# A change to a kernel

A Trainium2 kernel in Tile for eight cores. Each change is traced through the code before it is run; then its result is given, and at the end why.

## The inputs

From the reference program:

~~~python
D_MODEL = 1024
BATCH = 1
SEQ = 256
DEPTH = 2
HEAD_DIM = 64
N_GROUPS = 4
GROUP_WIDTH = D_MODEL // N_GROUPS
GROUP_HEADS = GROUP_WIDTH // HEAD_DIM
MIX_WIDTH = N_GROUPS * GROUP_WIDTH
IN_COLS = 9 * GROUP_WIDTH
MOBA_BLOCK = 256
MOBA_TOPK = 3
MOBA_QCHUNK = 16
DILATED_CFGS = ((128, 1), (512, 4), (2048, 16))
BAND = 128
CONV_WIDTH = 31
FFN_CONV_WIDTH = 3
D_FF = 2816
N_MEM = 256
ROPE_THETA = 10000.0
EPS = 1e-6
ATTN_SCALE = HEAD_DIM ** -0.5
kernel_name = 'hybrid_moba_dilated_conformer_block'
_drawn_inputs = setup_float32
def setup_float32(seed: int = 0) -> dict:
    key = jax.random.key(0)
    ks = jax.random.split(key, 24)
    f32 = jnp.float32
    def nrm(k, shape, scale):
        return jax.random.normal(k, shape, f32) * scale
    def gain(k, shape):
        return 1.0 + 0.02 * jax.random.normal(k, shape, f32)
    return {
        'x': nrm(ks[0], (BATCH, SEQ, D_MODEL), 1.0),
        'mem': nrm(ks[1], (BATCH, N_MEM, D_MODEL), 1.0),
        'norm_mix': gain(ks[2], (DEPTH, D_MODEL)),
        'w_in': nrm(ks[3], (DEPTH, D_MODEL, IN_COLS), D_MODEL ** -0.5),
        'q_norm_a': gain(ks[4], (DEPTH, HEAD_DIM)),
        'k_norm_a': gain(ks[5], (DEPTH, HEAD_DIM)),
        'q_norm_b': gain(ks[6], (DEPTH, HEAD_DIM)),
        'k_norm_b': gain(ks[7], (DEPTH, HEAD_DIM)),
        'q_norm_m': gain(ks[8], (DEPTH, HEAD_DIM)),
        'k_norm_m': gain(ks[9], (DEPTH, HEAD_DIM)),
        'mem_norm': gain(ks[10], (DEPTH, D_MODEL)),
        'w_mem_kv': nrm(ks[11], (DEPTH, D_MODEL, 2 * GROUP_WIDTH), D_MODEL ** -0.5),
        'conv_w': nrm(ks[12], (DEPTH, CONV_WIDTH, GROUP_WIDTH), CONV_WIDTH ** -0.5),
        'conv_b': nrm(ks[13], (DEPTH, GROUP_WIDTH), 0.02),
        'conv_ln_g': gain(ks[14], (DEPTH, GROUP_WIDTH)),
        'conv_ln_b': nrm(ks[15], (DEPTH, GROUP_WIDTH), 0.02),
        'w_conv_out': nrm(ks[16], (DEPTH, GROUP_WIDTH, GROUP_WIDTH), GROUP_WIDTH ** -0.5),
        'out_norm': gain(ks[17], (DEPTH, MIX_WIDTH)),
        'w_out': nrm(ks[18], (DEPTH, MIX_WIDTH, D_MODEL), MIX_WIDTH ** -0.5),
        'norm_ffn': gain(ks[19], (DEPTH, D_MODEL)),
        'w_up': nrm(ks[20], (DEPTH, D_MODEL, 2 * D_FF), D_MODEL ** -0.5),
        'ffn_conv_w': nrm(ks[21], (DEPTH, FFN_CONV_WIDTH, 2 * D_FF), FFN_CONV_WIDTH ** -0.5),
        'ffn_conv_b': nrm(ks[22], (DEPTH, 2 * D_FF), 0.02),
        'w_down': nrm(ks[23], (DEPTH, D_FF, D_MODEL), D_FF ** -0.5),
    }
def setup_float32(seed=0):
    import zlib
    import numpy as np
    out = dict(_drawn_inputs(seed))
    spreads = {}
    factors = {'q_norm_a': 7.508,
     'k_norm_a': 6.61,
     'q_norm_b': 7.186,
     'k_norm_b': 6.813,
     'q_norm_m': 5.41,
     'k_norm_m': 5.119,
     'mem_norm': 3.676,
     'conv_ln_g': 4.91,
     'conv_ln_b': 5.162,
     'out_norm': 2.747,
     'norm_ffn': 3.852,
     'ffn_conv_b': 3.697}
    for name, (base, spread) in spreads.items():
        noise = np.random.default_rng([zlib.crc32(name.encode()), seed]).standard_normal(out[name].shape)
        drawn = base * np.exp(spread * noise) if base else spread * noise
        out[name] = __import__('jax').numpy.asarray(drawn.astype(out[name].dtype))
    for name, factor in factors.items():
        out[name] = (out[name] * factor).astype(out[name].dtype)
    return out
def setup_inputs():
    return {k: jnp.asarray(v).astype(jnp.bfloat16) for k, v in setup_float32(0).items()}
~~~

## The kernel

This version passes the check below. Parts that the changes do not touch are left out, as marked.

~~~python
import numpy as np
import ml_dtypes
from concourse import mybir
import concourse.bass as bass
AF = mybir.ActivationFunctionType
ALU = mybir.AluOpType
AX = mybir.AxisListType
ET = mybir.EngineType
f32 = mybir.dt.float32
f16 = mybir.dt.float16
bf = mybir.dt.bfloat16
GROUPS = [list(range(8))]
EPS = 1e-6
NEG = -1e30
LNEXP = "natural_log_exp_and_others"
SILU = "silu_and_others"
GAINS = ("q_norm_a", "k_norm_a", "q_norm_b", "k_norm_b", "q_norm_m", "k_norm_m")
CLAMP = -43.0
DIAG = (22, 31)
def input_shard_spec():
    return {"mem": (None, ("core_a", "core_b", "hbm"), None)}
def _tables():
# ... lines 23 to 43 left out
def kernel(tc, ins, outs):
    nc = tc.nc
    V, S, P, T, D = nc.vector, nc.scalar, nc.gpsimd, nc.tensor, nc.sync
# ... lines 47 to 58 left out
    def dma(out, in_, eng=None):
        i = (eng or D).dma_start(out=out, in_=in_)
        for g in gate[0] or ():
            tc.add_manual_dep(i.ins, g.ins.name, mybir.DependencyInfo(mybir.DependencyClass.Sync, mybir.DependencyReason.DATA), reason="order")
        return i
# ... lines 64 to 66 left out
    with tc.sbuf_pool(name="sb", bufs=1) as sb, tc.psum_pool(name="pp", bufs=1) as pp, \
            tc.manual_schedule(engines={ET.PE, ET.DVE, ET.Activation, ET.Pool}):
        cnt = [0]
        def ps(bank, shape, dt=f32):
            cnt[0] += 1
            n = int(np.prod(shape[1:]))
            t = pp.tile([128, 512 if dt == f32 else 1024], dt, name=f"bank{bank}_{cnt[0]}", tag=f"bank{bank}")
            v = t[0 : shape[0], 0:n]
            if len(shape) == 3:
                v = v.rearrange("p (a b) -> p a b", a=shape[1])
            elif len(shape) == 4:
                v = v.rearrange("p (a b c) -> p a b c", a=shape[1], b=shape[2])
            return v
        def st(shape, dt, name):
            cnt[0] += 1
            return sb.tile(shape, dt, name=f"{name}_{cnt[0]}")
        def sc(shape, dt, name, bufs=1):
            cnt[0] += 1
            return sb.tile(shape, dt, name=f"{name}_{cnt[0]}", tag=name, bufs=bufs)
        def bank_group():
            first = []
            def mm(out, lhsT, rhs, stop=False):
                i = T.matmul(out, lhsT, rhs, start=not first, stop=stop, skip_group_check=True)
                first.append(i)
                return i
            return mm
        def bc_mid(ap, k):
            return ap.unsqueeze(1).to_broadcast([ap.shape[0], k, ap.shape[1]])
        def bc_in(ap, n):
            return ap.unsqueeze(2).to_broadcast([ap.shape[0], ap.shape[1], n])
        act = S.activation
# ... lines 98 to 120 left out
        def load_self(l, parts=1, engs=(None, None)):
            n = 8 // parts
            for h in range(parts):
                for j in range(4):
                    src = (selfcol, selfcol + 256, memcol + 2048, selfcol + 512)[j]
                    dma(w4[l][:, n * h : n * h + n, 64 * j : 64 * j + 64],
                        ins["w_in"][l][128 * n * h : 128 * n * (h + 1), bass.ds(src, 64)].rearrange("(k p) c -> p k c", p=128), engs[h])
        def load_kv(l, js=range(2)):
            for j in js:
                dma(wkv[l][:, :, 64 * j : 64 * j + 64],
                    ins["w_mem_kv"][l][:, bass.ds(memcol + 256 * j, 64)].rearrange("(k p) c -> p k c", p=128))
        def load_conv(l, js=range(3)):
            for j in js:
                if j == 2:
                    dma(wco[l][:], ins["w_conv_out"][l].rearrange("(k p) c -> p k c", p=128))
                    continue
                dma(wcv[l][:, 4 * j : 4 * j + 4, :],
                    ins["w_in"][l][512 * j : 512 * j + 512, 1536:2048].rearrange("(k p) c -> p k c", p=128))
        def load_out_conv(l):
            dma(woc[l][:], ins["w_out"][l][512:768, :].rearrange("(k p) c -> p k c", p=128))
        def load_out(l, part):
            w = ins["w_out"][l]
            if part < 2:
                dma(wo[l][0:64, 4 * part : 4 * part + 4, :], w[256 * part : 256 * part + 256, :].rearrange("(k p) c -> p k c", p=64))
            else:
                dma(wo[l][64:128, 0:4, :], w[768:1024, :].rearrange("(k p) c -> p k c", p=64))
        def load_up(l, j):
            dma(wup[l][:, :, 352 * j : 352 * j + 352],
                ins["w_up"][l][:, bass.ds(pid * 352 + 2816 * j, 352)].rearrange("(k p) c -> p k c", p=128))
        def load_fr():
            for gv in range(2):
                c = bass.ds(pid * 352 + 2816 * gv, 352)
                dma(fr[3 * gv : 3 * gv + 3, :, :], ins["ffn_conv_w"][:, :, c].rearrange("l j c -> j l c"))
                dma(fr[6 + gv : 7 + gv, :, :], ins["ffn_conv_b"][:, c].rearrange("(o l) c -> o l c", o=1))
        def load_down(l):
            dma(wdn[l][:, 0:2, :], ins["w_down"][l][bass.ds(pid * 352, 256), :].rearrange("(k p) c -> p k c", p=128))
            dma(wdn[l][0:96, 2, :], ins["w_down"][l][bass.ds(pid * 352 + 256, 96), :])
# ... lines 158 to 164 left out
        on = ins["out_norm"]
# ... lines 166 to 183 left out
            dma(cv[12:16, :, 64:128], on[:, 768:1024].rearrange("l (r p) -> r l p", p=64))
            dma(cv[0:8, :, :], ins["norm_ffn"].rearrange("l (r p) -> r l p", p=128))
            load_out(0, 2)
            load_conv(0, (2,))
            load_out_conv(0)
        ones = st([128, 128], bf, "ones")
        P.memset(ones[:], 2.0 ** -10)
        eps = st([128, 2], f32, "eps")
        P.memset(eps[:, 0:1], EPS)
        P.memset(eps[:, 1:2], EPS / 256)
        eps1, eps256 = eps[:, 0:1], eps[:, 1:2]
        for j, nm in enumerate(GAINS):
            dma(gr[j : j + 1, :, :], ins[nm].rearrange("(o l) d -> o l d", o=1), P)
        dma(pick[:], pick_d[bass.ds(pid // 4, 1)].rearrange("o a b c -> (o a) b c"), P)
        onesh = st([128, 128], f16, "onesh")
        P.memset(onesh[:], 1.0)
        ones18 = st([128, 128], bf, "ones18")
        P.memset(ones18[:], 2.0 ** -18)
        on256 = st([128, 128], bf, "on256")
        P.memset(on256[:], 2.0 ** -8)
        d1 = st([128, 128], bf, "d1")
        P.memset(d1[:], 0.0)
        P.memset(d1[0:64, 0:64], 2.0 ** -8)
        P.memset(d1[64:128, 64:128], 2.0 ** -8)
        NP = 4
        KP = 8 // NP
        hts = {"m": [st([128, KP, 288], f16, f"htm{h}") for h in range(NP)], "f": [st([128, KP, 256], f16, f"htf{h}") for h in range(NP)]}
        for h in range(NP):
            P.memset(hts["m"][h][:, :, 0:32], 0.0)
        msm = st([128, 9, 34], f32, "msm")
        msf = st([128, 256], f32, "msf")
        P.memset(msm[:, 0, :], 1.0)
        ub = [st([128, 258], f16, f"ub{i}") for i in range(6)]
        for i in range(6):
            P.memset(ub[i][:, 0:2], 0.0)
        snd = st([128, 8, 32], f16, "snd")
        P.memset(snd[64:128, :, :], 0.0)
        def hview(key, i):
            t = hts[key][i]
            return t[:, :, 32:288] if key == "m" else t[:]
        def hk(key, k):
            return hview(key, k // KP)[:, k % KP, :]
        def warm(bank, n):
            p = ps(bank, [128, 4, 128])
            for _ in range(n):
                T.matmul(p, ones[:], bc_mid(ones[:], 4), start=True, stop=True)
        def rstd(out, src, bias_ap, scale=1.0):
            act(out, src, AF.Ln, bias=bias_ap, scale=scale)
            act(out, out, AF.Exp, scale=-0.5)
        warm(5, 5)
        ssx = st([128, 2], f32, "ssx")
        junk = sc([128, 8, 4, 32], bf, "part10")
        junk = junk[:].rearrange("p a b c -> p (a b c)")
        junk2 = sc([128, 8, 4, 32], bf, "part11")
        junk2 = junk2[:].rearrange("p a b c -> p (a b c)")
        xmT_p = ps(6, [128, 8, 64], bf)
        xps = [ps(h, [128, 4, 256], bf) for h in range(2)]
        mhT = st([128, 8, 256], f16, "mhT")
        xT = st([128, 8, 32], f32, "xT")
        idf = st([128, 128], f32, "idf")
        mh = [st([128, 8, 32], f16, f"mh{l}") for l in range(2)]
        def gather_mem(l):
            with tc.collective(replica_groups=GROUPS, shared_outs=[mhT[:]], sems=1) as cc:
                inc = cc.remote_dma_broadcast_einops(
                    mhT[:].rearrange("p k (R f) -> p k R f", R=8), mh[l][:], remote_sem=cc.sems[0], repeat="R p k f -> S p k R f")
                cc.wait_inc(cc.sems[0], inc, acquire=[mhT[:]])
        mcol0 = st([128, 2, 2], f32, "mcol0")
        def start_own():
            p = ps(3, [128, 8, 32], bf)
            for k in range(8):
                T.transpose(p[:, k, :], xm[0:32, 128 * k : 128 * k + 128], idb[0:32, 0:32])
            S.copy(xT[:], p)
            P.tensor_copy(idf[:], idb[:])
            P.tensor_tensor(mh[1][:], mr[:], bc_in(gmem[:, 1, :], 32), ALU.mult)
        def start_ms():
            V.tensor_scalar(mcol0[:, 1, :], ssx[:], 2.0 ** -18, None, ALU.mult)
            rstd(mcol0[:, 0, :], mcol0[:, 1, :], eps256)
        def start_msb():
            p = ps(4, [128, 256])
            for t in range(2):
                ids = st([128, 128], f16, f"ids{t}")
                V.tensor_scalar(ids[:], idb[:], mcol0[:, 0, t : t + 1], None, ALU.mult)
                T.matmul(p[:, 128 * t : 128 * t + 128], onesh[:], ids[:], start=True, stop=True)
            return p
        def end_msb(p):
            S.copy(msm[:, 1:9, 0:32], p.rearrange("p (a b) -> p a b", a=8))
        tabA = [st([128, 2, 3, 64], f16, f"tabA{l}") for l in range(2)]
        tabB = [st([128, 2, 2, 64], f16, f"tabB{l}") for l in range(2)]
        Gs = st([128, 4, 2, 64], f32, "Gs")
        cvT = st([128, 2, 86], f32, "cvT")
        fT = st([128, 2, 3, 8], f32, "fT")
        def start_tabs():
            G = ps(7, [128, 4, 2, 64])
            for j in range(4):
                T.matmul(G[:, j, :, :], pick[:, j, :], gr[:], start=True, stop=True)
            def copies():
                S.copy(Gs[:], G)
                for l in range(2):
                    V.tensor_tensor(tabA[l][:, :, 2, :], bc_mid(Gs[:, 2, l, :], 2), bc_mid(Gs[:, 3, l, :], 2), ALU.mult)
            def tabs(l, G, ts=range(2)):
                eng = V if l == 0 else P
                sw = bass.AP(G.tensor, G.offset + 64 * l + 32, [list(G.ap[0]), [128, 2], [-32, 2], [1, 32]])
                for t in ts:
                    eng.tensor_tensor(tabA[l][:, t, 0:2, :], G[:, 0:2, l, :], bc_mid(csT[:, t, 0, :], 2), ALU.mult)
                    cs1 = csT[:, t, 1, :].rearrange("p (h d) -> p h d", h=2)
                    cs1 = cs1.unsqueeze(1).to_broadcast([128, 2, 2, 32])
                    eng.tensor_tensor(tabB[l][:, t, :, :].rearrange("p b (h d) -> p b h d", h=2), sw, cs1, ALU.mult)
            tabs_of.append(lambda l, ts=range(2): tabs(l, Gs[:], ts))
            copies()
        def start_cw():
            p = ps(4, [128, 2, 62], bf)
            for l in range(2):
                T.transpose(p[:, l, :], cw[:, l, :], idb[0:62, 0:62])
            V.tensor_copy(cvT[:, :, 24:86], p)
        def start_cv():
            p = ps(5, [128, 2, 24], bf)
            for l in range(2):
                T.transpose(p[:, l, :], cv[:, l, :], idb[0:24, 0:24])
            V.tensor_copy(cvT[:, :, 8:24], p[:, :, 8:24])
            V.tensor_scalar(cvT[:, :, 0:8], p[:, :, 0:8], 1.0 / 16, None, ALU.mult)
        def start_fr():
            p2 = ps(7, [128, 2, 3, 8], bf)
            for l in range(2):
                for t in range(3):
                    w = min(128, 352 - 128 * t)
                    T.transpose(p2[0:w, l, t, :], fr[:, l, 128 * t : 128 * t + w], idb[0:8, 0:8])
            V.tensor_copy(fT[:, :, 0:2, :], p2[:, :, 0:2, :])
            return V.tensor_copy(fT[0:96, :, 2, :], p2[0:96, :, 2, :])
        dgc = [st([128, 2 * n, 128], f16, f"dgc{l}") for l, n in enumerate(DIAG)]
        def conv_diag(l, a, b, eng):
            eng.tensor_tensor(dgc[l][:, a:b, :], bc_mid(idb[:], b - a), bc_in(cvT[:, l, 24 + a : 24 + b], 128), ALU.mult)
        made = [0, 0]
        def diags(l, n):
            for _ in range(n):
                a, b = made[l], min(made[l] + 4, 2 * DIAG[l])
                if a < b:
                    conv_diag(l, a, b, P)
                made[l] = b
        def diags_v(l, n):
            for _ in range(n):
                a, b = made[l], min(made[l] + 4, 2 * DIAG[l])
                for j in range(a, b):
                    V.tensor_scalar(dgc[l][:, j, :], idb[:], cvT[:, l, 24 + j : 25 + j], None, ALU.mult)
                made[l] = b
        for t in range(2):
            for k in range(8):
# ... lines 330 to 336 left out
        V.tensor_scalar(gmix[:], gp0[:, :, 0:8], 1.0 / 16, None, ALU.mult)
        gmem = st([128, 2, 8], f32, "gmem")
        V.tensor_copy(gmem[:], gp0[:, :, 8:16])
        for k in range(8):
            T.transpose(xmT_p[:, k, 32:64], xm[32:64, 128 * k : 128 * k + 128], idb[32:64, 32:64])
        sq0 = st([128, 8, 32], bf, "sq0")
        def x_out(k):
            V.tensor_scalar(hk("m", 2 * k), xps[0][:, k, :], gmix[:, 0, 2 * k : 2 * k + 1], None, ALU.mult)
            act(hk("m", 2 * k + 1), xps[1][:, k, :], AF.Copy, scale=gmix[:, 0, 2 * k + 1 : 2 * k + 2])
# ... lines 346 to 348 left out
        V.tensor_tensor(sq0[:], raw[:], raw[:], ALU.mult)
        warm(5, 2)
        mp0 = ps(5, [128, 32])
        for k in range(8):
            T.matmul(mp0, ones[:], sq0[:, k, :], start=(k == 0), stop=(k == 7))
        warm(3, 3)
        rm = st([128, 32], f32, "rm")
        mr = sc([128, 8, 32], f32, "rog")
        x_out(1)
        rstd(rm[:], mp0, eps1)
        x_out(2)
        x_out(3)
        start_cw()
        V.tensor_tensor(mr[:], raw[:], bc_mid(rm[:], 8), ALU.mult)
        gate[0] = [V.tensor_tensor(mh[0][:], mr[:], bc_in(gmem[:, 0, :], 32), ALU.mult)]
        diags(0, 1)
        gather_mem(0)
        later_loads()
# ... lines 367 to 370 left out
        C_FFN, C_ON, C_ONC, C_CB, C_LG, C_LB, C_CW = 0, 8, 16, 18, 20, 22, 24
        kmT = [st([64, 256], f16, f"kmT{l}") for l in range(2)]
        vmm = [None, None]
        def mem_steps(l, b0, b1):
            o = {}
            def proj_k():
                o["kt"] = ps(b0, [64, 2, 256])
                for k in range(8):
                    T.matmul(o["kt"][:, 0, :], wkv[l][:, k, 0:64], mhT[:, k, :], start=(k == 0), stop=(k == 7))
            def proj_v():
                o["vp"] = ps(b1, [128, 2, 64])
                for t in range(2):
                    for k in range(8):
                        T.matmul(o["vp"][:, t, :], mhT[:, k, 128 * t : 128 * t + 128], wkv[l][:, k, 64:128], start=(k == 0), stop=(k == 7))
            def stats():
                sq = sc([64, 256], bf, "ksq")
                act(sq[:], o["kt"][:, 0, :], AF.Square)
                T.matmul(o["kt"][:, 1, :], ones[0:64, 0:64], sq[:], start=True, stop=True)
                o["rs"] = sc([64, 256], f32, "krs")
                rstd(o["rs"][:], o["kt"][:, 1, :], eps1[0:64], 16.0)
            def copied():
                vmm[l] = sc([128, 2, 64], f16, "vm")
                S.copy(vmm[l][:], o["vp"])
            def scaled():
                V.tensor_tensor(kmT[l][:], o["kt"][:, 0, :], o["rs"][:], ALU.mult)
            return proj_k, proj_v, stats, copied, scaled
        def mix(l, x, extra=()):
# ... lines 398 to 400 left out
            def a_proj0():
                o["pq"] = [ps(2 + t, [128, 256]) for t in range(2)]
                for k in range(6):
                    for t in range(2):
                        T.matmul(o["pq"][t], hk("m", k)[:, 128 * t : 128 * t + 128], w4[l][:, k, :], start=(k == 0), stop=False)
            def a_proj1():
                for t in range(2):
                    for k in range(6, 8):
                        T.matmul(o["pq"][t], hk("m", k)[:, 128 * t : 128 * t + 128], w4[l][:, k, :], start=False, stop=(k == 7))
# ... lines 410 to 421 left out
            def a_ev(t):
                qf = o["qf", t] = sc([128, 4, 64], f16, f"qf{t}")
                S.copy(qf[:].rearrange("p a b -> p (a b)"), o["pq"][t])
                sq = o["sq", t] = sc([128, 3, 64], f32, f"asq{t}")
                act(sq[:], qf[:, 0:3, :], AF.Square)
            def a_rope(t):
                qf = o["qf", t]
                t1 = o["t1", t] = sc([128, 3, 64], f16, f"t1{t}")
                V.tensor_tensor(t1[:], qf[:, 0:3, :], tabA[l][:, t, :, :], ALU.mult)
                t2 = o["t2", t] = sc([128, 2, 64], f16, f"t2{t}")
                pa = qf[:, 0:2, :]
                swapped = bass.AP(pa.tensor, pa.offset + 32, [list(pa.ap[0]), [64, 2], [-32, 2], [1, 32]])
                V.tensor_tensor(t2[:].rearrange("p b (h d) -> p b h d", h=2), swapped,
                                tabB[l][:, t, :, :].rearrange("p b (h d) -> p b h d", h=2), ALU.mult)
            def a_red(t):
                ss = o["ss", t] = sc([128, 3], f32, f"ass{t}")
                V.tensor_reduce(ss[:], o["sq", t][:], AX.X, ALU.add)
                rstd(ss[:], ss[:], o["e"][:, t : t + 1], 1.0 / 64)
                V.tensor_tensor(o["t1", t][:, 0:2, :], o["t1", t][:, 0:2, :], o["t2", t][:], ALU.add)
            def a_qn(t):
                qn = o["qn", t] = sc([128, 3, 64], f16, f"qn{t}")
                V.tensor_tensor(qn[:], o["t1", t][:], bc_in(o["ss", t][:], 64), ALU.mult)
                o["tp", t] = ps(t, [64, 2, 128], f16)
                for j in range(2):
                    T.transpose(o["tp", t][:, j, :], qn[:, j, :], idh)
                if t == 0:
                    o["tm"] = ps(7, [64, 2, 128], f16)
                T.transpose(o["tm"][:, t, :], qn[:, 2, :], idh)
            def a_v():
                v = o["v"] = sc([128, 2, 64], f16, "v")
                for t in range(2):
                    if l == 0:
                        act(v[:, t, :], o["qf", t][:, 3, :], AF.Copy, scale=o["rv"][:, t : t + 1])
                    else:
                        P.tensor_scalar(v[:, t, :], o["qf", t][:, 3, :], o["rv"][:, t : t + 1], None, ALU.mult)
            def a_qkT(t):
                if t == 0:
                    o["qkT"] = sc([64, 2, 2, 128], f16, "qkT")
                    V.tensor_copy(o["qkT"][:, 0, :, :], o["tp", t])
                else:
                    V.tensor_copy(o["qkT"][:, 1, :, :], o["tp", t])
                    o["qmT"] = sc([64, 1, 128], f16, "qmT")
                    S.copy(o["qmT"][:], o["tm"][:, bass.ds(pid // 4, 1), :])
            def a_s0():
                for n, s in (("lg", [128, 384]), ("nm", [128, 3]), ("sm", [128, 3]), ("ars", [128, 3])):
                    o[n] = sc(s, f32, n)
                o["pr"] = sc([128, 640], f16, "pr")
                o["pT"] = sc([128, 5, 128], f16, "pT")
                o["lp", 0] = ps(2, [128, 128])
                T.matmul(o["lp", 0], o["qkT"][:, 0, 0, :], o["qkT"][:, 0, 1, :], start=True, stop=True)
            def a_s1():
                o["lp", 1] = ps(3, [128, 256])
                T.matmul(o["lp", 1].rearrange("p (a b) -> p a b", a=2), o["qkT"][:, 1, 0, :], o["qkT"][:, :, 1, :], start=True, stop=True)
            def a_s2():
                o["lp", 2] = ps(6, [128, 256])
                T.matmul(o["lp", 2], o["qmT"][:, 0, :], kmT[l][:], start=True, stop=True)
            RNG = ((0, 128), (128, 384), (384, 640))
            def a_max(i):
                a, b = RNG[i]
                lp = o["lp", i]
                if i < 2:
                    V.tensor_tensor_reduce(out=o["lg"][:, a:b], in0=lp, in1=bias[:, a:b], scale=-1.0, scalar=1e38,
                                           op0=ALU.add, op1=ALU.min, accum_out=o["nm"][:, i : i + 1])
                    act(o["pr"][:, a:b], o["lg"][:, a:b], AF.Exp, bias=o["nm"][:, i : i + 1], scale=-1.0, accum_out=o["sm"][:, i : i + 1])
                else:
                    V.tensor_reduce(o["nm"][:, 2:3], lp, AX.X, ALU.max, negate=True)
                    act(o["pr"][:, a:b], lp, AF.Exp, bias=o["nm"][:, 2:3], accum_out=o["sm"][:, 2:3])
            def a_pn(i):
                a, b = RNG[i]
                V.reciprocal(o["ars"][:, i : i + 1], o["sm"][:, i : i + 1])
                V.tensor_scalar(o["pr"][:, a:b], o["pr"][:, a:b], o["ars"][:, i : i + 1], None, ALU.mult)
                n = (b - a) // 128
                o["pt", i] = ps((0, 1, 7)[i], [128, n, 128], f16)
                for j in range(n):
                    T.transpose(o["pt", i][:, j, :], o["pr"][:, a + 128 * j : a + 128 * j + 128], idh)
            def a_pT(i):
                a, b = (0, 1, 3)[i], (1, 3, 5)[i]
                if i == 1:
                    V.tensor_copy(o["pT"][:, a:b, :], o["pt", i])
                else:
                    S.copy(o["pT"][:, a:b, :], o["pt", i])
            def a_pv(i):
                v, pT = o["v"], o["pT"]
                if i == 0:
                    o["po"] = ps(2, [64, 256])
                    T.matmul(o["po"][:, 0:128], v[:, 0, :], pT[:, 0, :], start=True, stop=True)
                elif i == 1:
                    T.matmul(o["po"][:, 128:256], v[:, 0, :], pT[:, 1, :], start=True, stop=False)
                    T.matmul(o["po"][:, 128:256], v[:, 1, :], pT[:, 2, :], start=False, stop=True)
                    gate[0] = [V.tensor_copy(snd[0:64, :, :].rearrange("p a b -> p (a b)"), o["po"])]
                else:
                    pm = ps(6, [128, 128])
                    for j in range(2):
                        T.matmul(pm[64:128, :], vmm[l][:, j, :], pT[:, 3 + j, :], start=(j == 0), stop=(j == 1), tile_position=(0, 64))
                    gate[0].append(S.copy(snd[64:128, bass.ds((pid // 4) * 4, 4), :], pm[64:128, :].rearrange("p (a b) -> p a b", a=4)))
            def a_send():
                rcv = o["rcv"] = sc([128, 8, 32], f16, "rcv")
                with tc.collective(replica_groups=GROUPS, shared_outs=[rcv[:]], sems=1) as cc:
                    inc = cc.remote_dma_broadcast_einops(rcv[:], snd[:], remote_sem=cc.sems[0], rearrange="R p S f -> S p R f")
                    cc.wait_inc(cc.sems[0], inc, acquire=[rcv[:]])
            def c_win(i):
                if i == 0:
                    o["win"] = sc([128, 8, 64], f16, "win")
                    o["rw"] = sc([128, 64], f16, "rw")
                    (V if l == 0 else P).tensor_copy(o["rw"][:].rearrange("p (a b) -> p a b", a=2), msm[:, bass.ds(pid, 2), 0:32])
                for q in range(i * NP // 2, (i + 1) * NP // 2):
                    (V if l == 0 or q >= 2 else P).tensor_tensor(o["win"][:, KP * q : KP * q + KP, :], hts["m"][q][:, :, bass.ds(pid * 32, 64)], bc_mid(o["rw"][:], KP), ALU.mult)
            def c_proj(i):
                if i == 0:
                    o["cp"] = ps(4, [128, 4, 64])
                    o["cmm"] = bank_group()
                for k in range(4 * i, 4 * i + 4):
                    for c in range(4):
                        o["cmm"](o["cp"][:, c, :], wcv[l][:, k, 128 * c : 128 * c + 128], o["win"][:, k, :], stop=(k == 7))
            def c_gate():
                g = o["g"] = sc([128, 2, 64], f32, "cg")
                V.tensor_scalar(g[:], o["cp"][:, 2:4, :], CLAMP, None, ALU.max)
            def sigmoid(g):
                act(g, g, AF.Exp, scale=-1.0)
                act(g, g, AF.Ln, bias=1.0)
                act(g, g, AF.Exp, scale=-1.0)
            def c_sig(i):
                g = o["g"][:]
                if i == 0:
                    act(g, g, AF.Exp, scale=-1.0)
                elif i == 1:
                    act(g, g, AF.Ln, bias=1.0)
                else:
                    act(g, g, AF.Exp, scale=-1.0)
            def c_u():
                u = o["u"] = sc([128, 2, 64], f16, "cu")
                V.tensor_tensor(u[:], o["cp"][:, 0:2, :], o["g"][:], ALU.mult)
                o["cz"] = ps(5, [128, 512])
                o["czmm"] = bank_group()
            def c_prod():
                j0, j1 = DIAG[l], 31
                o["prod"] = sc([128, 2 * (j1 - j0), 32], f16, "prod")
                ua = o["u"][:]
# ... lines 560 to 565 left out
                )
            def c_diag(j0, j1):
                for j in range(j0, j1):
                    for t in range(2):
                        o["czmm"](z(32 * t, 1), dgc[l][:, 2 * j + t, :], o["u"][:, t, 2 + j : 34 + j], stop=(j == 30))
            def c_sum():
                for j in range(31 - DIAG[l]):
                    o["czmm"](o["cz"][:, 0:64], idh, o["prod"][:, 2 * j : 2 * j + 2, :], stop=(j == 30 - DIAG[l]))
            def z(a, n):
                r = o["cz"][:, a : a + 32 * n]
                return r.rearrange("p (t r) -> p t r", t=n) if n > 1 else r
            def c_y0():
                y = sc([128, 2, 32], f16, "cy")
                V.tensor_tensor(y[:], z(0, 2), bc_in(cvT[:, l, C_CB : C_CB + 2], 32), ALU.add)
                for a in range(2):
                    for b in range(2):
                        T.matmul(z(64, 2)[:, a, :], cen1 if a == b else cen0, y[:, b, :], start=(b == 0), stop=(b == 1))
            def c_y1():
                ysq = sc([128, 2, 32], bf, "cysq")
                act(ysq[:], z(64, 2), AF.Square)
                yg = o["yg"] = sc([128, 2, 32], f32, "cyg")
                V.tensor_tensor(yg[:], z(64, 2), bc_in(cvT[:, l, C_LG : C_LG + 2], 32), ALU.mult)
                vp = ps(0, [128, 32])
                for t in range(2):
                    T.matmul(vp, on256[:], ysq[:, t, :], start=(t == 0), stop=(t == 1))
                o["cr"] = sc([128, 32], f32, "crs")
                rstd(o["cr"][:], vp, eps1)
            def c_ln():
                y = o["y2"] = sc([128, 2, 32], f32, "cy2")
                V.tensor_tensor(y[:], o["yg"][:], bc_mid(o["cr"][:], 2), ALU.mult)
                V.tensor_tensor(y[:], y[:], bc_in(cvT[:, l, C_LB : C_LB + 2], 32), ALU.add)
                e = o["e2"] = sc([128, 2, 32], f32, "ce2")
                V.tensor_scalar(e[:], y[:], CLAMP, None, ALU.max)
                sigmoid(e[:])
            def c_out():
                s = sc([128, 2, 32], f16, "cs")
                V.tensor_tensor(s[:], o["y2"][:], o["e2"][:], ALU.mult)
                for c in range(2):
                    for k in range(2):
                        T.matmul(z(160, 2)[:, c, :], wco[l][:, k, 128 * c : 128 * c + 128], s[:, k, :], start=(k == 0), stop=(k == 1))
            def c_cog():
                og = o["cog"] = sc([128, 2, 32], f16, "cog")
                V.tensor_tensor(og[:], z(160, 2), bc_in(cvT[:, l, C_ONC : C_ONC + 2], 32), ALU.mult)
                osq = o["cosq"] = sc([128, 2, 32], bf, "cosq")
                act(osq[:], z(160, 2), AF.Square)
            def c_gp():
                gp = ps(1, [128, 32])
                for t in range(2):
                    T.matmul(gp, on256[:], o["cosq"][:, t, :], start=(t == 0), stop=(t == 1))
                o["cr2"] = sc([128, 32], f32, "crs2")
                rstd(o["cr2"][:], gp, eps1)
            def c_mm():
                cn = sc([128, 2, 32], f16, "cn")
                V.tensor_tensor(cn[:], o["cog"][:], bc_mid(o["cr2"][:], 2), ALU.mult)
                for h in range(2):
                    for c in range(2):
                        for d in range(4):
                            e = 4 * h + d
                            o["wmm"][h](o["wp"][h][:, d, :], woc[l][:, c, 128 * e : 128 * e + 128], cn[:, c, :], stop=(c == 1))
            def p_sq():
                rcv = o["rcv"]
                dyn = bass.ds((pid // 4) * 4, 4)
                sq = sc([128, 8, 32], bf, "rsq")
                V.tensor_tensor(sq[0:64, :, :], rcv[0:64, :, :], rcv[0:64, :, :], ALU.mult)
                V.tensor_tensor(sq[64:128, 0:4, :], rcv[64:128, dyn, :], rcv[64:128, dyn, :], ALU.mult)
                gp = ps(7, [128, 2, 32])
                for r in range(4, 8):
                    T.matmul(gp[:, 1, :], d1[0:64, :], sq[0:64, r, :], start=(r == 4), stop=(r == 7))
                for r in range(4):
                    T.matmul(gp[:, 0, :], d1[:], sq[:, r, :], start=(r == 0), stop=(r == 3))
                og = o["og"] = sc([128, 8, 32], f32, "rog")
                P.tensor_tensor(og[0:64, :, :], rcv[0:64, :, :], bc_in(cvT[0:64, l, C_ON : C_ON + 8], 32), ALU.mult)
                P.tensor_tensor(og[64:128, 0:4, :], rcv[64:128, dyn, :], bc_in(cvT[64:128, l, C_ON : C_ON + 4], 32), ALU.mult)
                o["rs"] = sc([128, 2, 32], f32, "ors")
                rstd(o["rs"][:], gp, eps1)
            def p_mx():
                rs, og = o["rs"], o["og"]
                mx = o["mx"] = sc([128, 8, 32], f16, "mx")
                V.tensor_tensor(mx[:, 0:4, :], og[:, 0:4, :], bc_mid(rs[:, 0, :], 4), ALU.mult)
                V.tensor_tensor(mx[0:64, 4:8, :], og[0:64, 4:8, :], bc_mid(rs[0:64, 1, :], 4), ALU.mult)
            def p_mm():
                o["wp"] = [ps(b, [128, 4, 32]) for b in (3, 4)]
                o["wmm"] = [bank_group() for _ in range(2)]
            def p_half(h):
                    mx = o["mx"]
                    for r in (4, 5, 6, 7, 0, 1, 2, 3):
                        n = 128 if r < 4 else 64
                        for d in range(4):
                            e = 4 * h + d
                            o["wmm"][h](o["wp"][h][:, d, :], wo[l][0:n, r, 128 * e : 128 * e + 128], mx[0:n, r, :])
            both = [
                (0.0, a_proj0), (0.73, a_proj1), (1.35, lambda: a_ev(0)), (1.4, a_ms),
                (1.8, lambda: a_ev(1)), (1.9, lambda: a_rope(0)), (2.2, lambda: a_red(0)),
                (2.4, lambda: a_rope(1)), (2.45, lambda: a_red(1)), (2.5, lambda: a_qn(0)), (2.61, lambda: a_qkT(0)), (2.62, a_s0),
                (2.7, lambda: a_qn(1)), (2.8, lambda: a_max(0)), (2.9, lambda: a_qkT(1)), (3.8, a_s1),
            ]
            early = [
                (1.38, lambda: warm(5, 3)), (2.82, lambda: c_win(0)), (2.83, lambda: c_win(1)),
                (3.95, lambda: c_proj(0)), (4.0, lambda: a_max(1)), (4.01, a_v),
                (4.02, lambda: a_pn(0)), (4.075, a_s2), (4.08, lambda: c_proj(1)), (4.1, lambda: a_pn(1)), (4.12, lambda: a_pT(0)),
                (4.2, lambda: a_max(2)), (4.3, c_gate), (4.31, lambda: c_sig(0)), (4.32, lambda: c_sig(1)),
                (4.4, lambda: a_pT(1)), (4.41, lambda: a_pv(0)), (4.42, lambda: c_sig(2)), (4.5, lambda: a_pn(2)), (4.56, c_u),
                (4.6, lambda: a_pv(1)), (4.61, lambda: c_diag(0, 10)), (4.7, lambda: a_pT(2)),
                (4.75, lambda: a_pv(2)), (4.8, a_send),
                (4.86, lambda: c_diag(10, 17)), (4.861, c_prod),
                (4.9, lambda: c_diag(17, DIAG[0])), (4.95, c_sum), (5.0, c_y0), (5.1, c_y1), (5.4, c_ln), (5.5, p_sq), (5.75, c_out), (5.8, c_cog), (5.85, p_mx), (7.05, c_gp), (7.1, p_mm), (7.2, lambda: p_half(0)), (7.3, lambda: p_half(1)), (7.5, c_mm),
            ]
            late = [
                (1.45, lambda: c_win(0)), (1.46, lambda: c_win(1)), (1.5, lambda: c_proj(0)), (1.7, lambda: c_proj(1)), (1.95, a_v),
                (2.55, c_gate), (2.56, lambda: c_sig(0)), (2.57, lambda: c_sig(1)), (2.58, lambda: c_sig(2)),
                (3.2, c_u), (3.85, a_s2), (3.9, lambda: a_pn(0)), (3.92, lambda: c_diag(0, 10)), (3.95, lambda: a_pT(0)), (4.0, lambda: a_max(1)), (4.1, lambda: a_max(2)),
                (4.2, lambda: c_diag(10, 20)), (4.4, lambda: a_pn(1)), (4.42, lambda: a_pv(0)), (4.43, lambda: c_diag(20, 31)),
                (4.5, lambda: a_pn(2)), (4.51, c_y0), (4.55, lambda: a_pT(1)), (4.6, lambda: a_pT(2)), (4.7, lambda: a_pv(1)), (4.8, lambda: a_pv(2)),
                (4.85, a_send), (4.9, c_y1), (5.0, c_ln), (6.0, p_sq),
                (6.5, c_out), (6.6, c_cog), (6.61, p_mx), (6.65, c_gp), (6.8, p_mm), (6.9, lambda: p_half(0)), (7.0, lambda: p_half(1)), (7.3, c_mm),
            ]
            for t, f in both + (early if l == 0 else late):
                add(t, f)
            for _, _, f in sorted(steps, key=lambda s: (s[0], s[1])):
                f()
            return o["wp"], x
        def all_gather(key, h, mo):
            ms = msm if key == "m" else msf
            dst = [hview(key, i).rearrange("p k (R f) -> p k R f", R=8) for i in range(NP)]
            outs_ = [t[:] for t in hts[key]] + [ms[:]]
            with tc.collective(replica_groups=GROUPS, shared_outs=outs_, sems=NP + 1) as cc:
                inc = []
                for i in range(NP):
                    inc.append(cc.remote_dma_broadcast_einops(dst[i], h[i][:], remote_sem=cc.sems[i], repeat="R p k f -> S p k R f"))
                if key == "m":
                    inc.append(cc.remote_dma_broadcast_einops(msm[:, 1:9, :], mo[:], remote_sem=cc.sems[NP], repeat="R p f -> S p R f"))
                else:
                    dm = msf[:].rearrange("p (R f) -> p R f", R=8)
                    inc.append(cc.remote_dma_broadcast_einops(dm, mo[:, 0:32], remote_sem=cc.sems[NP], repeat="R p f -> S p R f"))
                for i in range(NP + 1):
                    cc.wait_inc(cc.sems[i], inc[i], acquire=[outs_[i]])
        def residual(x, delta, g, key):
            xn = sc([128, 8, 32], f32, "xn", 2)
            sq = sc([128, 8, 32], bf, "nsq")
            h = [sc([128, KP, 32], f16, "h", 2 * NP) for _ in range(NP)]
            for i in range(2):
                a = slice(4 * i, 4 * i + 4)
                V.tensor_tensor(xn[:, a, :], x[:, a, :], delta[i], ALU.add)
                for q in range(i * NP // 2, (i + 1) * NP // 2):
                    b = slice(KP * q, KP * q + KP)
                    V.tensor_tensor(h[q][:], xn[:, b, :], bc_in(g[:, b], 32), ALU.mult)
            act(sq[:], xn[:], AF.Square)
            warm(5, 3)
            p = ps(6, [128, 32])
            for k in range(8):
                T.matmul(p, ones18[:], sq[:, k, :], start=(k == 0), stop=(k == 7))
            mo = sc([128, 34], f32, "mo", 2)
            act(mo[:, 0:32], p, AF.Ln, bias=eps256)
            gate[0] = [act(mo[:, 0:32], mo[:, 0:32], AF.Exp, scale=-0.5)]
            if key == "m":
                jk = sc([128, 2, 32], f32, "jk")
                for a, src in ((1, p), (0, mo[:, 0:32])):
                    gate[0].append(V.tensor_tensor_reduce(out=jk[:, a, :], in0=src, in1=own32, scale=1.0, scalar=0.0,
                                                          op0=ALU.mult, op1=ALU.add, accum_out=mo[:, 32 + a : 33 + a]))
            all_gather(key, h, mo)
            warm(5, 1)
            return xn[:]
        def prep_diag(l, t):
            w = min(128, 352 - 128 * t)
            src = fT[0:w, l, t, 0:6].unsqueeze(2).to_broadcast([w, 6, w])
            P.tensor_tensor(dg[l][0:w, :, 0:w], bc_mid(idb[0:w, 0:w], 6), src, ALU.mult)
            src = fT[:, l, 1, 3:6].unsqueeze(2).to_broadcast([128, 3, 128])
            P.tensor_tensor(dv[l][:], bc_mid(idb[:], 3), src, ALU.mult)
        def ffn(l, in_wait):
            W = [min(128, 352 - 128 * t) for t in range(3)]
            ups, cps, hs = {}, {}, {}
            def up(i, q):
                t, gv = divmod(i, 2)
                w = W[t]
                if q == 0:
                    ups[i] = ps(i % 4, [128, 256])
                c0 = 352 * gv + 128 * t
                for k in range(KP * q, KP * q + KP):
                    T.matmul(ups[i][0:w, :], wup[l][:, k, c0 : c0 + w], hk("f", k), start=(k == 0), stop=(k == 7))
            def evac(i):
                w = W[i // 2]
                V.tensor_tensor(ub[i][0:w, 2:258], ups[i][0:w, :], msf[0:w, :], ALU.mult)
            def conv(i):
                t, gv = divmod(i, 2)
                w = W[t]
                cps[i] = ps({3: 2, 4: 3, 5: 0}[i], [128, 256])
                for j in range(3):
                    m = dv[l][:, j, :] if i == 3 else dg[l][0:w, 3 * gv + j, 0:w]
                    T.matmul(cps[i][0:w, :], m, ub[i][0:w, j : j + 256], start=(j == 0), stop=(j == 2))
                if gv == 0:
                    hs["a", t] = sc([128, 256], f16, f"fa{t}")
                    act(hs["a", t][0:w, :], cps[i][0:w, :], AF.Silu, bias=fT[0:w, l, t, 6:7])
            def gate_val(t):
                    i, w = 2 * t + 1, W[t]
                    hs[t] = sc([128, 256], bf, f"fh{t}")
                    V.scalar_tensor_tensor(hs[t][0:w, :], cps[i][0:w, :], fT[0:w, l, t, 7:8], hs["a", t][0:w, :], ALU.add, ALU.mult)
# ... lines 762 to 775 left out
            def glu(t):
                hs[t] = sc([128, 256], bf, f"fh{t}")
                V.tensor_tensor(hs[t][0 : W[t], :], hs["y", 2 * t + 1][0 : W[t], :], hs["a", t][0 : W[t], :], ALU.mult)
# ... lines 779 to 787 left out
            def whole(i):
                for q in range(NP):
                    up(i, q)
# ... lines 791 to 801 left out
            whole(5)
            tap(2, 1)
            evac(5)
            tap(2, 2)
            acc = [ps(4 + b, [128, 2, 256]) for b in range(4)]
            mms = [bank_group() for _ in range(4)]
            def down(t, b):
                w = W[t]
                for kk in range(2):
                    d0 = 128 * (2 * b + kk)
                    mms[b](acc[b][:, kk, :], wdn[l][0:w, t, d0 : d0 + 128], hs[t][0:w, :], stop=(t == 2))
            conv(3)
            conv(4)
            conv(5)
            S.preload_act_table_set(LNEXP)
            gate_val(1)
            gate_val(2)
            n = 2 if l == 1 else 4
            part = [sc([128, 8, 8 // n, 32], bf, f"part{l}{i}") for i in range(n)]
            rcv = [sc([128, 8, 8 // n, 32], bf, f"prc{l}{i}") for i in range(n)]
            for b in range(4):
                down(0, b)
            for h in range(2):
                for t in (1, 2):
                    for b in (2 * h, 2 * h + 1):
                        down(t, b)
                for b in (2 * h, 2 * h + 1):
                    if l == 1:
                        dst = part[h][:, :, slice(b % 2, b % 2 + 3, 2), :]
                    else:
                        dst = part[b][:]
                    dst = dst.rearrange("p s k r -> p k s r")
                    src = acc[b].rearrange("p k (s r) -> p k s r", s=8)
                    if b % 2 == 0:
                        V.tensor_copy(dst, src)
                    else:
                        gate[0] = [S.copy(dst, src)]
            with tc.collective(replica_groups=GROUPS, shared_outs=[t[:] for t in rcv], sems=n) as cc:
                inc = []
                for i in range(n):
                    inc.append(cc.remote_dma_broadcast_einops(rcv[i][:], part[i][:], remote_sem=cc.sems[i], rearrange="R p S k f -> S p R k f"))
                for i in range(n):
                    cc.wait_inc(cc.sems[i], inc[i], acquire=[rcv[i][:]])
            in_wait()
            return rcv
        def summed(rcv):
            out = []
            for i in range(2):
                p = ps(i, [128, 4, 32])
                mm = bank_group()
                for b in range(2):
                    for r in range(8):
                        mm(p[:, 2 * b : 2 * b + 2, :], idb[:], rcv[2 * i + b][:, r, :, :], stop=(r == 7))
                out.append(p)
            return out
        msb = []
        mk, mv, mt, mc, ms_ = mem_steps(0, 6, 5)
        dg = [None, None]
        dv = [None, None]
        def diag(l):
            dg[l] = st([128, 6, 128], bf, f"dg{l}")
            dv[l] = st([128, 3, 128], bf, f"dv{l}")
            prep_diag(l, 2)
        extra = [
            (0.55, 22, lambda: diags(0, 12)),
            (1.95, 0, lambda: msb.append(start_msb())),
            (2.56, 2, lambda: end_msb(msb[0])),
            (2.55, 4, mk),
            (3.78, 5, mv),
            (3.79, 6, mt),
            (3.9, 7, mc),
            (4.05, 8, ms_),
            (4.43, 9, start_cv),
            (4.86, 10, lambda: load_up(0, 0)),
            (4.87, 11, lambda: load_up(0, 1)),
            (5.2, 12, start_own),
            (4.865, 12, lambda: tabs_of[0](1)),
            (4.88, 18, lambda: load_down(0)),
            (4.865, 19, load_fr),
            (4.87, 13, lambda: diags(1, 2)),
            (7.8, 15, lambda: diags(1, 4)),
        ]
        wp, x = mix(0, xT[:], extra)
        x = residual(x, wp, cvT[:, 0, C_FFN : C_FFN + 8], "f")
        gate[0] = [start_fr()]
        gather_mem(1)
        load_self(1)
        diag(0)
        diags(1, 14 - made[1] // 4)
        load_kv(1)
        load_conv(1, (0,))
        mk, mv, mt, mc, ms_ = mem_steps(1, 2, 6)
        def mem_in_wait():
            mk()
            mt()
            mv()
            ms_()
            mc()
        rcv = ffn(0, mem_in_wait)
        load_conv(1, (1, 2))
        x = residual(x, summed(rcv), gmix[:, 1, :], "m")
        load_out_conv(1)
        diags_v(1, 2)
        load_out(1, 0)
        load_out(1, 1)
        load_out(1, 2)
        load_up(1, 0)
        wp, x = mix(1, x, [(5.2, 3, lambda: diag(1)), (4.86, 0, lambda: load_up(1, 1)), (4.87, 1, lambda: load_down(1))])
        x = residual(x, wp, cvT[:, 1, C_FFN : C_FFN + 8], "f")
        xr = st([128, 2, 128], f32, "xr")
        def turn_x():
            for i in range(2):
                p = ps(2 + i, [128, 2, 128])
                for b in range(2):
                    for q in range(2):
                        c = 64 * i + 32 * q
                        T.matmul(p[c : c + 32, b, :], x[:, 4 * i + 2 * q + b, :], idf[:], start=True, stop=True, tile_position=(0, c))
                V.tensor_copy(xr[64 * i : 64 * i + 64, :, :], p[64 * i : 64 * i + 64, :, :])
        rcv = ffn(1, turn_x)
        full = [xs[64 * i : 64 * i + 64, :, :].rearrange("p a (b c) -> p (a b) c", c=256) for i in range(2)]
        xo = st([128, 2, 128], bf, "xo")
        for i in range(2):
            p = ps(i, [128, 2, 128])
            h = slice(64 * i, 64 * i + 64)
            for r in range(8):
                for b in range(2):
                    T.matmul(p[h, b, :], rcv[i][:, r, 2 * b : 2 * b + 2, :], idb[:], start=(r == 0 and b == 0), stop=(r == 7),
                             skip_group_check=True, tile_position=(0, 64 * i))
            V.tensor_tensor(xo[h, :, :], p[h, :, :], xr[h, :, :], ALU.add)
        with tc.collective(replica_groups=GROUPS, shared_outs=full, sems=2) as cc:
            inc = []
            for i in range(2):
                inc.append(cc.remote_dma_broadcast_einops(full[i], xo[64 * i : 64 * i + 64, :, :].rearrange("p a b -> p (a b)"), remote_sem=cc.sems[i], repeat="R p f -> S p R f"))
            for i in range(2):
                cc.wait_inc(cc.sems[i], inc[i], acquire=[full[i]])
        o = outs[0][0].rearrange("(R r) (q c) -> q r R c", r=32, q=4)
        for q in range(4):
            (D if q % 2 == 0 else S).dma_start(out=o[q], in_=full[q // 2][32 * (q % 2) : 32 * (q % 2) + 32, :, :])
~~~

## The check

Each version is built for the chip and then run in the instruction-level simulator with its race detector on. The run must end, and the outputs must be finite and agree with the reference within bounds. A version can fail by a data race, a semaphore race, a deadlock, NaN or inf, wrong values, a read of memory that it has not written, or a refusal by the build. The simulator fills memory that was never written with NaN and refuses most reads of bytes that still belong to an earlier tile. Tile gives a tile its slot at its first write; tiles of one tag take their slots in the order in which the code first writes them, while other ready work may be reordered; a deadlock over slots is found when the kernel is built.

## Change 1, to the kernel above

~~~diff
--- before.py
+++ after.py
@@ -636,8 +636,10 @@
                 og = o["og"] = sc([128, 8, 32], f32, "rog")
                 P.tensor_tensor(og[0:64, :, :], rcv[0:64, :, :], bc_in(cvT[0:64, l, C_ON : C_ON + 8], 32), ALU.mult)
                 P.tensor_tensor(og[64:128, 0:4, :], rcv[64:128, dyn, :], bc_in(cvT[64:128, l, C_ON : C_ON + 4], 32), ALU.mult)
+                o["gp"] = gp
+            def p_rs():
                 o["rs"] = sc([128, 2, 32], f32, "ors")
-                rstd(o["rs"][:], gp, eps1)
+                rstd(o["rs"][:], o["gp"], eps1)
             def p_mx():
                 rs, og = o["rs"], o["og"]
                 mx = o["mx"] = sc([128, 8, 32], f16, "mx")
@@ -660,15 +662,14 @@
                 (2.7, lambda: a_qn(1)), (2.8, lambda: a_max(0)), (2.9, lambda: a_qkT(1)), (3.8, a_s1),
             ]
             early = [
-                (1.38, lambda: warm(5, 3)), (2.82, lambda: c_win(0)), (2.83, lambda: c_win(1)),
-                (3.95, lambda: c_proj(0)), (4.0, lambda: a_max(1)), (4.01, a_v),
-                (4.02, lambda: a_pn(0)), (4.075, a_s2), (4.08, lambda: c_proj(1)), (4.1, lambda: a_pn(1)), (4.12, lambda: a_pT(0)),
-                (4.2, lambda: a_max(2)), (4.3, c_gate), (4.31, lambda: c_sig(0)), (4.32, lambda: c_sig(1)),
-                (4.4, lambda: a_pT(1)), (4.41, lambda: a_pv(0)), (4.42, lambda: c_sig(2)), (4.5, lambda: a_pn(2)), (4.56, c_u),
-                (4.6, lambda: a_pv(1)), (4.61, lambda: c_diag(0, 10)), (4.7, lambda: a_pT(2)),
+                (1.38, lambda: warm(5, 3)), (2.57, a_v), (2.82, lambda: c_win(0)), (2.83, lambda: c_win(1)),
+                (3.95, lambda: c_proj(0)), (3.96, lambda: c_proj(1)), (4.0, lambda: a_max(1)),
+                (4.02, lambda: a_pn(0)), (4.06, c_gate), (4.07, lambda: c_sig(0)), (4.075, a_s2), (4.076, lambda: warm(2, 2)), (4.1, lambda: a_pn(1)), (4.12, lambda: a_pT(0)),
+                (4.15, lambda: c_sig(1)), (4.2, lambda: a_max(2)), (4.25, lambda: c_sig(2)),
+                (4.4, lambda: a_pT(1)), (4.41, lambda: a_pv(0)), (4.45, c_u), (4.46, lambda: c_diag(0, 10)), (4.5, lambda: a_pn(2)),
+                (4.55, c_prod), (4.6, lambda: a_pv(1)), (4.61, lambda: c_diag(10, 17)), (4.7, lambda: a_pT(2)),
                 (4.75, lambda: a_pv(2)), (4.8, a_send),
-                (4.86, lambda: c_diag(10, 17)), (4.861, c_prod),
-                (4.9, lambda: c_diag(17, DIAG[0])), (4.95, c_sum), (5.0, c_y0), (5.1, c_y1), (5.4, c_ln), (5.5, p_sq), (5.75, c_out), (5.8, c_cog), (5.85, p_mx), (7.05, c_gp), (7.1, p_mm), (7.2, lambda: p_half(0)), (7.3, lambda: p_half(1)), (7.5, c_mm),
+                (4.9, lambda: c_diag(17, DIAG[0])), (4.95, c_sum), (5.0, c_y0), (5.05, p_sq), (5.1, c_y1), (5.15, p_rs), (5.4, c_ln), (5.5, p_mx), (5.6, lambda: warm(1, 3)), (5.75, c_out), (5.8, c_cog), (7.05, c_gp), (7.1, p_mm), (7.2, lambda: p_half(0)), (7.3, lambda: p_half(1)), (7.5, c_mm),
             ]
             late = [
                 (1.45, lambda: c_win(0)), (1.46, lambda: c_win(1)), (1.5, lambda: c_proj(0)), (1.7, lambda: c_proj(1)), (1.95, a_v),
@@ -676,7 +677,7 @@
                 (3.2, c_u), (3.85, a_s2), (3.9, lambda: a_pn(0)), (3.92, lambda: c_diag(0, 10)), (3.95, lambda: a_pT(0)), (4.0, lambda: a_max(1)), (4.1, lambda: a_max(2)),
                 (4.2, lambda: c_diag(10, 20)), (4.4, lambda: a_pn(1)), (4.42, lambda: a_pv(0)), (4.43, lambda: c_diag(20, 31)),
                 (4.5, lambda: a_pn(2)), (4.51, c_y0), (4.55, lambda: a_pT(1)), (4.6, lambda: a_pT(2)), (4.7, lambda: a_pv(1)), (4.8, lambda: a_pv(2)),
-                (4.85, a_send), (4.9, c_y1), (5.0, c_ln), (6.0, p_sq),
+                (4.85, a_send), (4.9, c_y1), (5.0, c_ln), (6.0, p_sq), (6.1, p_rs),
                 (6.5, c_out), (6.6, c_cog), (6.61, p_mx), (6.65, c_gp), (6.8, p_mm), (6.9, lambda: p_half(0)), (7.0, lambda: p_half(1)), (7.3, c_mm),
             ]
             for t, f in both + (early if l == 0 else late):
@@ -871,14 +872,14 @@
             (3.79, 6, mt),
             (3.9, 7, mc),
             (4.05, 8, ms_),
-            (4.43, 9, start_cv),
+            (4.44, 9, start_cv),
             (4.86, 10, lambda: load_up(0, 0)),
             (4.87, 11, lambda: load_up(0, 1)),
             (5.2, 12, start_own),
             (4.865, 12, lambda: tabs_of[0](1)),
             (4.88, 18, lambda: load_down(0)),
             (4.865, 19, load_fr),
-            (4.87, 13, lambda: diags(1, 2)),
+            (5.06, 13, lambda: diags(1, 2)),
             (7.8, 15, lambda: diags(1, 4)),
         ]
         wp, x = mix(0, xT[:], extra)
~~~

### Trace

1. The diff, hunk by hunk.
- Hunk 1 splits `p_sq`: it now ends at `o["gp"] = gp`, and `p_rs` writes `o["rs"]` (tag "ors") from `o["gp"]` (bank 7).
- Hunk 2, layer 0's `early` list: `a_v` 4.01→2.57, `c_proj(1)` 4.08→3.96, `c_gate` 4.3→4.06 (bank 4), `c_sig` to 4.07, 4.15 and 4.25, new `warm(2, 2)` at 4.076 (bank 2), `c_u` 4.56→4.45 (bank 5), `c_diag(0, 10)` to 4.46, `c_prod` to 4.55, `c_diag(10, 17)` to 4.61, `p_sq` 5.5→5.05 (bank 7, tags "rsq", "rog"), `p_rs` 5.15, `p_mx` 5.85→5.5, new `warm(1, 3)` at 5.6 (bank 1).
- Hunk 3, `late`: `p_rs` at 6.1.
- Hunk 4, `extra`: `start_cv` 4.43→4.44 (bank 5), `diags(1, 2)` 4.87→5.06 (Pool, `dgc[1]`).

2. The order that results. `sorted(steps, key=lambda s: (s[0], s[1]))` merges both lists with `extra` by time; lines 398-400, which take `extra` in, are left out, but the triples carry time and tie index. The engines PE, DVE, Activation and Pool are under `tc.manual_schedule`, so each runs its work in this order. Around the moved steps: 4.41 `a_pv(0)`, 4.44 `start_cv`, 4.45 `c_u`, 4.46 `c_diag(0, 10)`, 4.5, 4.55 `c_prod`, 4.6, 4.61, 4.7, 4.75, 4.8 `a_send`, 4.9, 4.95, 5.0 `c_y0`, 5.05 `p_sq`, 5.06 `diags(1, 2)`, 5.1 `c_y1`, 5.15 `p_rs`, 5.2 `start_own`, 5.4 `c_ln`, 5.5 `p_mx`.

3. `a_v` at 2.57: are its inputs written? It reads `o["qf", t][:, 3, :]`, written by `a_ev` at 1.35 and 1.8, and `o["rv"]`. The writer of `rv` is not printed. In layer 1 `a_v` stands at 1.95, so there `rv` exists by then; `a_ms` at 1.4 is common to both layers but left out. The tile `v` is first written here in layer 0, with no earlier holder of its tag printed. Nothing printed speaks against it.

4. Bank 4: `start_msb` takes it at 1.95 and `end_msb` reads it at 2.56. `c_proj(0)` takes it at 3.95, `c_proj(1)` finishes k = 4..7 at 3.96, and `c_gate` reads columns 2:4 at 4.06. The last read of `cp` is `c_u` at 4.45, while `p_mm` takes bank 4 again at 7.1. The sigmoid chain runs 4.07, 4.15, 4.25 before `c_u` reads `o["g"]`. Closed by those times.

5. Bank 2 and `warm(2, 2)` at 4.076: does a live tile sit there? `pq[0]` was last read by `a_ev(0)` at 1.35; `lp 0`, written at 2.62, was last read by `a_max(0)` at 2.8. `po` is first written by `a_pv(0)` at 4.41. The warm tile has only PE accesses, all earlier on PE than that write. It closes.

6. Bank 5: holders in order are the `warm(5, 3)` tile at 1.38, `vp` (3.78, read at 3.9 by `copied`), `start_cv`'s transposes at 4.44 with two VectorE reads there, then `cz`. `ps(5, [128, 512])` is called inside `c_u` at 4.45, but its first write is `c_diag(0, 10)` at 4.46. Had `start_cv` come right after that write, `cz` would block it; at 4.44 it comes before. For `c_diag`, trips j = 0, 5, 9 read `dgc[0]` columns 0..1, 10..11 and 18..19; `diags(0, 1)` plus `diags(0, 12)` provide 13 trips of 4, capped at 44. Covered.

7. `c_prod` at 4.55 reads `o["u"]`, written at 4.45; its body is partly left out. `c_sum` reads `prod` at 4.95. The order holds.

8. Bank 7 with the split: `pt 2` is written at 4.5 and read by `a_pT(2)` at 4.7. `gp` is written at 5.05, read by `p_rs` at 5.15. `o["rs"]` exists before `p_mx` at 5.5. Bank 1: `pt 1` is read at 4.4, `warm(1, 3)` comes at 5.6, `c_gp` at 7.05. In layer 1 `p_rs` at 6.1 lies between `p_sq` at 6.0 and `p_mx` at 6.61. All settled.

9. The SBUF tags of `p_sq`. It writes `sq` under "rsq" and `og = o["og"] = sc([128, 8, 32], f32, "rog")`. `sc` has `bufs=1`, so "rog" has one slot. Who else uses "rog"? Before `mix`: `mr = sc([128, 8, 32], f32, "rog")`, written by `V.tensor_tensor(mr[:], raw[:], bc_mid(rm[:], 8), ALU.mult)`. Its readers are the VectorE line that makes `mh[0]`, and in `start_own`: `P.tensor_tensor(mh[1][:], mr[:], bc_in(gmem[:, 1, :], 32), ALU.mult)`.

10. When does that last read come? `extra` still holds `(5.2, 12, start_own)`, an unchanged context line. Before the change `p_sq` stood at 5.5, after 5.2, so `mr` was done before `og` claimed the slot. Now `p_sq` stands at 5.05. Pool's order becomes: at 5.05 the two `P.tensor_tensor(og[...])` writes, at 5.06 `diags(1, 2)`, at 5.2 `P.tensor_copy(idf[:], idb[:])` and then the read of `mr`.

11. Could the slot be free anyway? The first write of `og` takes the slot only once `mr` is released, and the release depends on every accessor of `mr`, the Pool read at 5.2 among them. That read stands behind the `og` write on the same engine. Could the scheduler take the read first? Pool is named in `manual_schedule(engines={ET.PE, ET.DVE, ET.Activation, ET.Pool})`, so its order is the code's. A second slot would need `bufs=2`, and neither call passes it. The shapes are equal, 128 × 8 × 32 fp32, and the name is equal, so it is truly one slot. The write waits for the read, and the read waits for the write: a cycle independent of timing.

12. Remaining places. `diags(1, 2)` at 5.06 reads `cvT`, filled by `start_cw` and `start_cv`, and writes `dgc[1]`, which has its own tile. `p_sq` at 5.05 puts VectorE's wait for `rcv` ahead of `c_y1`; the send at 4.8 precedes it on every core, so no further cycle follows from that. The `rstd` in `p_rs` is ScalarE reading PSUM, which the Trainium skill's PSUM page permits.

13. Weighing. The bank moves of steps 4 to 8 close, and `a_v` rests on an unprinted line with nothing against it. The "rog" slot is a certain fault: `og` at 5.05 needs the slot that `mr` holds until 5.2 on the same Pool queue. A cycle over a slot is found when the kernel is built, before any value is computed. The forecast is a deadlock at the build.

Verdict before the run: it deadlocks (chance of passing: 3 in 100).

### Result

The version deadlocked.

~~~text
concourse.bass_interp.DeadlockException: Deadlock detected!
Tile rog_141_657 (needed by I-658, InstTensorTensor from kernel.py::637) is waiting for a slot of tag 'rog' of pool 'sb' (bufs=1); all of that tag's slots are held by rog_79_288.
If the tiles on a line above must be live at the same time, raise bufs= for their tag or give some of them another tag.
Core 0, ins I-659, InstTensorTensor from kernel.py::638 deadlocked waiting for instruction I-658, InstTensorTensor from kernel.py::637 to start in instruction I-659
Core 0, ins I-660, InstTensorTensor from kernel.py::314 deadlocked waiting for instruction I-659, InstTensorTensor from kernel.py::638 to start in instruction I-660
Core 0, ins I-661, InstTensorTensor from kernel.py::314 deadlocked waiting for instruction I-660, InstTensorTensor from kernel.py::314 to start in instruction I-661
Core 0, ins I-685, InstTensorCopy from kernel.py::256 deadlocked waiting for instruction I-661, InstTensorTensor from kernel.py::314 to start in instruction I-685
Core 0, ins I-686, InstTensorTensor from kernel.py::257 deadlocked waiting for instruction I-685, InstTensorCopy from kernel.py::256 to start in instruction I-686
Core 0, ins I-696, InstTensorTensor from kernel.py::646 deadlocked waiting for instruction I-659, InstTensorTensor from kernel.py::638 to complete in instruction I-696
Core 0, ins I-696, InstTensorTensor from kernel.py::646 deadlocked waiting for instruction I-658, InstTensorTensor from kernel.py::637 to complete in instruction I-696
Core 0, ins I-697, InstTensorTensor from kernel.py::647 deadlocked waiting for instruction I-658, InstTensorTensor from kernel.py::637 to complete in instruction I-697
Core 0, ins I-697, InstTensorTensor from kernel.py::647 deadlocked waiting for instruction I-696, InstTensorTensor from kernel.py::646 to start in instruction I-697
Core 0, ins I-703, InstTensorTensor from kernel.py::602 dead
~~~

## Trying a fix

Steps 9 to 11 found it: `rog_141_657` is `og`, first written by I-658 at line 637, and the holder `rog_79_288` is `mr`. Its last reader, I-686 at line 257, is `start_own` at 5.2. That read must precede 5.05. The message is cut at I-703.

~~~diff
--- before.py
+++ after.py
@@ -876,5 +876,5 @@
             (4.86, 10, lambda: load_up(0, 0)),
             (4.87, 11, lambda: load_up(0, 1)),
-            (5.2, 12, start_own),
+            (5.04, 12, start_own),
             (4.865, 12, lambda: tabs_of[0](1)),
             (4.88, 18, lambda: load_down(0)),
~~~

At 5.04 Pool reads `mr` before `og` claims the slot at 5.05. Bank 3 is free there: `lp 1` was last read at 4.0 and `p_mm` takes the bank at 7.1. The inputs `xm`, `idb`, `mr` and `gmem` predate `mix`. No space is added. The other waits in the printed chain follow this slot. What remains is a fault hidden behind it, such as the unprinted writer of `rv` or body of `c_prod`. Chance of passing: 90 in 100.

The patched version passed the check.

The run confirms the cure: the patched version passed the check, though it was not run on a chip. "That read must precede 5.05" holds only while "rog" has one slot; a tag of its own for `mr`, or `bufs=2` on both calls, would also break the cycle, for SBUF space that no run tested. The price is that the transposes and `S.copy` of `start_own` now stand ahead of `p_sq`, `c_y1` and `p_rs`. One detail of the fix was wrong: `p_mm` at 7.1 only makes the tiles, and bank 3 is taken at its first write, in `p_half(0)` at 7.2. The bank is free at 5.04 all the same.

## Why change 1 failed

A new tile of a single-slot tag waits at its first write for every access to the earlier tile, and an engine under `tc.manual_schedule` keeps code order, so a last read queued behind that write on the same engine can never run. The rule comes from `sc`'s `bufs=1`, the engine list and the message. Before the change, `p_sq` at 5.5 came after `start_own` at 5.2, which protected these lines.

On a chip. The build stops while the instructions are being ordered, so no program exists and nothing reaches a chip.

The trace in hindsight. The forecast was right, by the real cause. Steps 9 to 11 decided it, and they hold. Recounted: 13 trips of 4 exceed the cap of 44 columns; `gp` goes from 5.05 to 5.15 with `pt 2` read at 4.7; the Pool order that step 10 lists agrees with the message. The patched version keeps the bank moves and the early `a_v`, so its pass settles those doubts of steps 3 to 8 for the simulator. Step 4 has one false detail: `p_mm` at 7.1 writes nothing, so bank 4 is taken again only by the first write of `p_half(1)` at 7.3; its conclusion stands. Step 3 rested on the unprinted writer of `rv`, step 7 partly on the unprinted body of `c_prod`, and step 2 on left-out lines that take in `extra`.

To carry over. When a step that first writes a tile of a single-slot tag is moved earlier in a manually ordered schedule, list every access to the tag's earlier tile, including those in helpers scheduled elsewhere, and check that none of them waits for that write. On the engine that does the write, each must come before it; on another engine, none may depend on the write or stand in the queue behind work that does. Moving such an access later calls for the same check.
